# A change to a kernel

A Trainium2 kernel in raw Bass. Each change is traced through the code before it is run; then its result is given, and at the end why.

## The inputs

From the reference program:

~~~python
D_MODEL = 1024
BATCH = 1
SEQ = 256
DEPTH = 2
HEAD_DIM = 64
HGRN_WIDTH = D_MODEL // 4
HGRN_HEADS = HGRN_WIDTH // HEAD_DIM
HGRN_KEY_DIM = HEAD_DIM
HGRN_VAL_DIM = HEAD_DIM
HGRN_KEY_WIDTH = HGRN_HEADS * HGRN_KEY_DIM
HGRN_CHUNK = 64
ATTN_WIDTH = 3 * D_MODEL // 8
ATTN_HEADS = ATTN_WIDTH // HEAD_DIM
DILATED_PAIRS = ((128, 1), (512, 4), (2048, 16))
ATTN_BLOCK = 128
NUM_BUCKETS = 32
MAX_DISTANCE = 2048
SSM_WIDTH = D_MODEL - HGRN_WIDTH - ATTN_WIDTH
SSM_HEADS = SSM_WIDTH // HEAD_DIM
SSM_GROUPS = 2
SSM_STATE = 128
SSM_CONV = 4
SSM_CHUNK = 64
SSM_CONV_CH = SSM_WIDTH + 2 * SSM_GROUPS * SSM_STATE
MIX_WIDTH = HGRN_WIDTH + ATTN_WIDTH + SSM_WIDTH
IN_SIZES = (HGRN_KEY_WIDTH, HGRN_KEY_WIDTH, HGRN_WIDTH, HGRN_WIDTH, ATTN_WIDTH, ATTN_WIDTH, ATTN_WIDTH, SSM_WIDTH, SSM_CONV_CH, SSM_HEADS)
IN_COLS = 2 * HGRN_KEY_WIDTH + 2 * HGRN_WIDTH + 3 * ATTN_WIDTH + SSM_WIDTH + SSM_CONV_CH + SSM_HEADS
PEER_HEADS = 8
PEER_NKEYS = 128
PEER_DKEY = 128
def setup_inputs(seed=0):
    out = dict(first_inputs(seed))
    for name, value in second_inputs(seed + 1).items():
        if name != "x":
            out[name + "_2"] = value
    return out
def setup_inputs(seed=0):
    import zlib
    import numpy as np
    out = dict(_drawn_inputs(seed))
    spreads = {}
    factors = {'hgrn_norm_w': 5.056,
     'q_norm_w': 8.0,
     'k_norm_w': 8.0,
     'rel_bias': 2.783,
     'ssm_d': 4.402,
     'ffn_norm_w': 8.0,
     'ret_gn_2': 8.0,
     'sg_ln_2': 8.0,
     'norm_xa_2': 8.0,
     'norm_mem_2': 8.0,
     'norm_ffn_2': 3.745,
     'final_norm_2': 2.852}
    for name, (base, spread) in spreads.items():
        noise = np.random.default_rng([zlib.crc32(name.encode()), seed]).standard_normal(out[name].shape)
        drawn = base * np.exp(spread * noise) if base else spread * noise
        out[name] = jnp.asarray(drawn.astype(out[name].dtype))
    for name, factor in factors.items():
        out[name] = (out[name] * factor).astype(out[name].dtype)
    return out
~~~

## The kernel

This version passes the check below. Parts that the changes do not touch are left out, as marked.

~~~python
from collections import defaultdict
from contextlib import ExitStack, contextmanager
import numpy as np
import concourse.bass as bass
from concourse import mybir
ALU = mybir.AluOpType
ACT = mybir.ActivationFunctionType
AX = mybir.AxisListType
F32 = mybir.dt.float32
F32R = mybir.dt.float32r
U32 = mybir.dt.uint32
P = 128
T = 256
D = 1024
TT = T // P
KD = D // P
DEPTH = 2
# ... lines 18 to 30 left out
HC = PEER_HEADS * 2
CHUNK = 64
SPANS = [32, 16, 8, 4, 2, 1]
MASKED = [16, 8, 4, 2, 1]
TINY = 1e-36
# ... lines 36 to 47 stand in the diff
RET_HEADS, RET_V = 4, 128
D_FF = 2816
KF = D_FF // P
HYBRID_BLOCKS = [
    ("w_in", 0, KD, 0, 512), ("w_in", 0, KD, 512, 256), ("w_in", 0, KD, 768, 512), ("w_in", 0, KD, 1280, 512),
# ... lines 53 to 56 left out
HI_SLOTS, RAW_SLOTS, CHUNK_SIZE = 4, 8, 1024
# ... lines 58 to 103 left out
CHUNKS = second_chunks()
# ... lines 105 to 120 left out
N_COMMON = 3 * P + 16
# ... lines 122 to 124 left out
class Steps:
    def __init__(self, before=None):
        self.known = before
        self.marks, self.per, self.turns, self.semaphores = {}, {}, {}, {}
class Program:
    def __init__(self, engine, own_name, steps):
        self.e, self.own_name, self.steps = engine, own_name, steps
        self.path, self.counts, self.layer = [], defaultdict(int), None
    def count(self, name=None, stream=None):
        counted = stream or self.own_name
        self.counts[counted] += 1
        if name:
            name = self.named(name)
            assert name not in self.steps.marks, name
# ... lines 139 to 144 stand in the diff
        for l in range(n):
            self.layer = f"{name}{l}"
            yield l
        self.layer = None
    @contextmanager
    def loop(self, name, turns):
        name = self.named(name)
        base = self.counts
        self.steps.turns[name] = turns
        with self.e.Fori(0, turns) as i:
            self.path.append((name, i, base))
            self.counts = defaultdict(int)
            yield i
        for counted, n in self.counts.items():
            self.steps.per[name, counted] = n
            base[counted] += turns * n
        self.path.pop()
        self.counts = base
    def value(self, counted, loops, value, back=0):
        known = self.steps.known
        semaphore = self.steps.semaphores[counted]
        if known is None:
            return semaphore, 1
        mine = {name: i for name, i, _ in self.path}
        shared = [loop for loop, _ in loops if loop in mine]
        moving = []
        for loop, base in loops:
# ... lines 172 to 185 left out
    def at(self, name, back=0):
        if self.steps.known is None:
            return self.steps.semaphores["dma_start"], 1
        marks = self.steps.known.marks
        if self.named(name) in marks:
            return self.value(*marks[self.named(name)], back)
        last = [f"{name}@hybrid{DEPTH - 1}"]
        return self.value(*marks[next(k for k in (name, *last) if k in marks)], back)
    def mine(self, lag=0):
        loops = [(loop, base[self.own_name]) for loop, _, base in self.path]
        return self.value(self.own_name, loops, self.counts[self.own_name] - lag)
# ... lines 197 to 221 left out
        at = 2 * (T + P) + REL + n * P
# ... lines 223 to 226 left out
        at = h * (T + P)
# ... lines 228 to 230 left out
    at = 4 * (T + P)
# ... lines 232 to 237 left out
def build(nc, dram, out, steps):
    ctx = ExitStack()
    with ctx:
        def sb(name, shape, dt=F32):
            return ctx.enter_context(nc.sbuf_tensor(name, shape, dt))
        for name in ("vector", "scalar", "tensor", "pool", *(f"dma_w{n}" for n in range(RAW_SLOTS)), "dma_down0", "dma_down1", "dma_up0",
                     "dma_up1", "dma_start", "dma_const", "dma_params", "dma_bias_out", "dma_bias_in", "dma_out", "dma_spill"):
            steps.semaphores[name] = ctx.enter_context(nc.semaphore(name))
        X = sb("x_res", [P, TT, D])
        with nc.sbuf_tensor("h_t", [P, KD, T], F32) as HT:
            pass
        HT_LO = sb("h_t_lo", [P, KD, T], F32R)
        with nc.sbuf_tensor("ring_lo", [P, RAW_SLOTS, CHUNK_SIZE], F32R) as RAW_LO:
            pass
        RING = sb("ring", [P, 2, 4096])
        RAW = RING[:, :, :].rearrange("p a (b n) -> p (a b) n", n=CHUNK_SIZE)
        COMMON = sb("common_sb", [P, N_COMMON])
        with nc.sbuf_tensor("hot_second", [P, 2, GROUP, 2, 64], F32R) as HOT2:
# ... lines 256 to 258 left out
        LB = sb("lower", [P, 16])
        STAT = sb("stat", [P, 128])
        with nc.sbuf_tensor("one_hot", [P, 3072], F32) as ONE:
            pass
        with nc.sbuf_tensor("hot_first", [P, 2, GROUP, P], F32R) as HOT1, \
                nc.sbuf_tensor("hot_mask", [P, GROUP, 64], F32) as MASK:
            pass
        with ExitStack() as second:
            second.enter_context(nc.sbuf_tensor("before_ya", [P, 3 * 512], F32))
# ... lines 268 to 270 left out
        KEYS = sb("keys", [P, P])
        with nc.sbuf_tensor("arena", [P, 32768], F32) as ARENA:
            pass
        with ExitStack() as second:
            def over(name, shape, dt=F32R):
                return second.enter_context(nc.sbuf_tensor(name, shape, dt))
# ... lines 277 to 280 left out
            W_HI = over("w_hi", [P, HI_SLOTS, CHUNK_SIZE])
# ... lines 282 to 285 left out
        with nc.sbuf_tensor("out_hi", [P, OUT_SLOTS, D], F32R) as OUT_HI:
            pass
        with nc.sbuf_tensor("held_lo", [P, HELD, 512], F32R) as HELD_LO:
            pass
        DOWN_HI, DOWN_LO = sb("down_hi", [P, 2, 2 * D], F32R), sb("down_lo", [P, 2, 2 * D], F32R)
        UP_HI, UP_LO = sb("up_hi", [P, 2, 2 * D], F32R), sb("up_lo", [P, 2, 2 * D], F32R)
        with nc.sbuf_tensor("hk_t", [P, 2, T], F32) as HK, nc.sbuf_tensor("gate_parts", [P, T, 2], F32R) as PARTS, \
                nc.sbuf_tensor("held_hi", [P, 2, 512], F32R) as HELD_HI:
            pass
        HT_HI = sb("h_t_hi", [P, KD, T], F32R)
        PS = ctx.enter_context(nc.psum_tensor("ps", [P, 8, 512], F32))
# ... lines 297 to 324 left out
        (MIX, BIAS, DT, DC, CD, HANK, QKT, SUM, RISE, GRAM, CROSS, RESET), _ = carve(
            mix_at, TT * D, AT_HEADS * (T + P), 6 * T, T, TT * 64, AT_HEADS * T, 6 * T, 2 * T, 2 * T, 4 * T, 2 * T, 2 * T)
# ... lines 327 to 334 left out
        (PQ, SC, SC2, CAND, EQ, TOPV, TOPI, TOPF, BESTI, KI, KF_, BESTV, OFF), end = carve(
            after_scr, PEER_HEADS * T, TT * HC * P, HC * P, *[PEER_HEADS * 256] * 2, *[HC * TOPK] * 3, P,
            2 * P, 2 * P, TT * P, TT * P)
# ... lines 338 to 344 left out
        BESTV, OFF = (split(a, "p (t n) -> p t n", t=TT) for a in (BESTV, OFF))
# ... lines 346 to 349 left out
        G = split(ARENA[:, 0:GATES], "p (t n) -> p t n", t=T)
        (SPAR, _, MT, MK, MV, _, Z3, YA, QKVG, ZG, GT, MER, QKR, QKT2, DM, MEMW), _ = carve(
            after_scr, N_SPAR, KD * T, KD * T, KD * T, TT * D, HI_SLOTS * CHUNK_SIZE, N_Z3, 2 * T, TT * 1536,
            TT * 512, TT * 3 * D, TT * D, TT * 512, 4 * T, 4 * (T + P), DEPTH * KD)
# ... lines 354 to 357 left out
        ABC, RT, R = DM[:, 0:4 * T], SCR_[:, 2 * T:6 * T], QKR
# ... lines 359 to 362 left out
        QKVG, ZG, GT, QKR, R, VN, YC = (split(a, "p (t n) -> p t n", t=TT) for a in (QKVG, ZG, GT, QKR, R, VN, YC))
# ... lines 364 to 377 left out
        def weight_block(sp, blocks, tag, l, j):
# ... lines 379 to 381 left out
            for half in range(2):
                kk = k // 2
                first = half * kk
# ... lines 385 to 389 left out
        def peer_block(sp, which, b, slot, l, name=None):
            n = 2 * D
            if which == "down":
                ap = bass.AP(tensor=dram["peer_down"].tensor, offset=l * (NKEYS * NKEYS * D) + b * (2 * P * D),
                             ap=[[D, P], [P * D, 2], [1, D]])
                view = RING[:, slot, 0:n].rearrange("p (j n) -> p j n", j=2)
            else:
                ap = bass.AP(tensor=dram["peer_up"].tensor, offset=l * (NKEYS * NKEYS * D) + b * (2 * D),
                             ap=[[NKEYS * D, P], [1, n]])
                view = RING[:, slot, n:2 * n]
            sp.e.dma_start(view, ap).then_inc(*sp.count(name, f"dma_{which}{slot}"))
        def gate_group(n):
            return ARENA[:, n * GROUP * 64:(n + 1) * GROUP * 64].rearrange("p (j n) -> p j n", j=GROUP)
        def gate_sums(name, n):
            bank = GATE_BANKS[name][n % 2]
# ... lines 405 to 410 stand in the diff
            return (2 * SPLIT.index(b) + j) % OUT_SLOTS
        def out_slot_free(b, j):
            n = 2 * SPLIT.index(b) + j
            if n < OUT_SLOTS:
                return f"out_mm{2 * n + 1}1"
            return f"out_mm{SPLIT[(n - OUT_SLOTS) // 2]}{(n - OUT_SLOTS) % 2}"
        def held_slot(b):
            return HELD_HI[:, SPLIT.index(b) % 2, :]
        def up_raw(b, j):
            return RING[:, b % 2, (2 + j) * D:(3 + j) * D]
# ... lines 421 to 466 left out
        def product(pe, tag, blocks, j, kind, src, bank, free=(), first=True, last=True):
            _, _, k, _, w = blocks[j]
# ... lines 469 to 487 left out
        def block_pieces(block):
            _, _, _, c0, w = block
            n = TT * w // 256 if c0 < 2560 else -(-w // P)
            return [(i, i == n - 1) for i in range(n)]
        def product_piece(pe, blocks, j, kind, n):
            _, _, k, _, w = blocks[j]
# ... lines 494 to 504 left out
        def hybrid_pool(p):
            for l in p.layers("hybrid", DEPTH):
                p.e.wait_ge(*p.at("hybrid_start"))
                p.e.wait_ge(*p.mine())
                p.e.tensor_tensor(LB[:, 15:16], COMMON[:, 0:1], COMMON[:, 0:1], ALU.add).then_inc(*p.count())
# ... lines 510 to 523 left out
        def hybrid_scalar(a, l):
# ... lines 525 to 532 left out
            for t in range(TT):
                a.e.activation(HV[:, t, :], PS[:, 2 + t, 0:HG_W], ACT.Copy).then_inc(*a.count("h1_ev" if t else None))
            a.e.wait_ge(*a.at("sum"))
            a.e.activation(RISE, SUM, ACT.Exp).then_inc(*a.count())
            a.e.wait_ge(*a.at("fall64"))
            a.e.activation(W64, W64, ACT.Exp, scale=-1.0).then_inc(*a.count("decay64"))
# ... lines 539 to 544 left out
            def tokens_out(j):
                _, _, _, c0, w = HYBRID_BLOCKS[j]
# ... lines 547 to 569 left out
            for s in (0, 64):
                a.e.activation(grams[s:s + 32, :, :, s + 32:s + 64],
                               PS[s:s + 32, 6:8, :].rearrange("p i (n t) -> p i n t", t=P)[:, :, :, s + 32:s + 64],
                               ACT.Copy).then_inc(*a.count("merge32" if s else None))
# ... lines 574 to 585 left out
            a.e.activation(DT[0:SS_HEADS, 0, :], PS[0:SS_HEADS, 3, T:2 * T], ACT.Copy).then_inc(*a.count("h5_ev"))
            a.e.wait_ge(*a.at("dt_neg"))
            a.e.activation(DT[0:SS_HEADS, 3, :], DT[0:SS_HEADS, 2, :], ACT.Exp).then_inc(*a.count())
            a.e.wait_ge(*a.mine())
            a.e.activation(DT[0:SS_HEADS, 3, :], DT[0:SS_HEADS, 3, :], ACT.Ln, bias=1.0).then_inc(*a.count())
            a.e.activation(STAT[0:SS_HEADS, 56:57], hpar("a_log")[0:SS_HEADS], ACT.Exp).then_inc(*a.count("dt_log"))
# ... lines 592 to 598 left out
            for n in range(5):
                a.e.wait_ge(*a.at(f"pt{n}"))
                w = min(4, 18 - 4 * n) * P
                a.e.activation(PT.rearrange("p h k t -> p (h k t)")[:, n * 512:n * 512 + w], PS[:, 4 + n % 4, 0:w],
                               ACT.Copy).then_inc(*a.count(f"pt{n}_ev"))
# ... lines 604 to 612 left out
            a.e.activation(SCORE, SCORE, ACT.Exp).then_inc(*a.count("dec_exp"))
# ... lines 614 to 616 left out
            for j in (10, 11):
                a.e.wait_ge(*a.at(f"h{j}_mm"))
                for b in range(2):
                    h = 4 * (j - 10) + 2 * b
                    a.e.activation(PQ[:, h:h + 2, :].rearrange("p h t -> p (h t)"), PS[:, 2 * (j % 2) + b, :],
                                   ACT.Copy).then_inc(*a.count(f"h{j}_ev" if b else None))
            for t in range(TT):
                a.e.wait_ge(*a.at(f"key_mm{t}"))
                for b in range(4):
# ... lines 626 to 648 stand in the diff
                a.e.activation(to[:, slot, :], raw(which, slot), ACT.Copy).then_inc(*a.count(name))
            def up_high(b, j):
                a.e.wait_ge(*a.at(f"up_in{b}{j}"))
                a.e.wait_ge(*a.at(out_slot_free(b, j)))
                a.e.activation(OUT_HI[:, out_slot(b, j), :], up_raw(b, j), ACT.Copy).then_inc(*a.count(f"up_hi{b}{j}"))
# ... lines 654 to 660 stand in the diff
                if b:
                    for n in GROUPS_OF[b - 1]:
# ... lines 663 to 676 stand in the diff
                a.e.activation(GELU[:, b, :], PS[:, 4 + b, :], ACT.Gelu_apprx_tanh).then_inc(*a.count(name))
            def coef_high(b, name):
                a.e.activation(COEF_HI[:, b, :], GELU[:, b, :], ACT.Copy).then_inc(*a.count(name))
            a.e.wait_ge(*a.at("act_in_first"))
            a.e.wait_ge(*a.at(f"outb_gate{GROUPS_OF_TOKENS - 1}"))
            with a.loop("peer", BLOCKS // 4 - 1):
                a.e.wait_ge(*a.at("act_in0", back=1))
                a.e.wait_ge(*a.at("coef_lo0", back=1))
                gelu(0, "gelu0")
                a.e.wait_ge(*a.at("down0"))
                high("down", 0, "down_hi0")
                a.e.wait_ge(*a.at("coef0"))
                a.e.wait_ge(*a.at("out0", back=1))
                coef_high(0, "coef_hi0")
                a.e.wait_ge(*a.at("up1", back=1))
                a.e.wait_ge(*a.at("out1", back=1))
                high("up", 1, "up_hi1")
                a.e.wait_ge(*a.at("act_in1"))
                a.e.wait_ge(*a.at("coef_lo1", back=1))
# ... lines 696 to 699 left out
                a.e.wait_ge(*a.at("out1", back=1))
# ... lines 701 to 718 left out
        def hybrid_tensor(pe, l):
# ... lines 720 to 877 left out
            for t in range(TT):
                for h in range(PEER_HEADS):
                    for c in range(2):
                        r = 64 * c
                        m = pe.e.matmul(PS[:, 4 * t + 2 * c + h // 4, (h % 4) * P:(h % 4 + 1) * P],
                                        PQ[r:r + 64, h, t * P:(t + 1) * P], KEYS[r:r + 64, :], start=True, stop=True)
                m.then_inc(*pe.count(f"key_mm{t}"))
            def act_half(b, bank, j):
                for kc in range(KD):
                    m = pe.e.matmul(PS[:, bank, j * T:(j + 1) * T],
# ... lines 888 to 899 stand in the diff
                if n >= 2:
                    pe.e.wait_ge(*pe.at(f"{name}_low{n - 2}"))
                for j in range(GROUP):
                    at = j % 4 * P
# ... lines 904 to 935 stand in the diff
                        pe.e.wait_ge(*pe.at(f"held_lo{b}"))
                        pe.e.wait_ge(*pe.at(f"up_lo{b}{j}"))
                        for t in range(TT):
                            o = slice(j * T + t * P, j * T + (t + 1) * P)
                            hi, lo = held_slot(b)[:, o], HELD_LO[:, b, o]
                            for half in range(2):
                                c = slice(half * 512, (half + 1) * 512)
                                w_hi, w_lo = OUT_HI[:, out_slot(b, j), c], RAW_LO[:, 4 * (b % 2) + 2 + j, c]
                                for x, w in ((hi, w_hi), (hi, w_lo), (lo, w_hi)):
# ... lines 945 to 953 stand in the diff
            def act_in_parts(b):
                for j in range(2):
                    for kc in range(KD):
                        o = slice(j * D + kc * P, j * D + (kc + 1) * P)
                        passes = ((DOWN_HI, HT_HI), (DOWN_HI, HT_LO), (DOWN_LO, HT_HI))
# ... lines 959 to 962 left out
            def out_of_parts(b, last=False):
                for j in range(2):
                    for t in range(TT):
                        for half in range(2):
                            o = slice(j * D + half * 512, j * D + (half + 1) * 512)
                            c = slice(j * T + t * P, j * T + (t + 1) * P)
                            passes = ((COEF_HI, UP_HI), (COEF_HI, UP_LO), (COEF_LO, UP_HI))
                            for n, (x, w) in enumerate(passes):
                                m = pe.e.matmul(PS[:, 2 * t + half, :], x[:, b, c], w[:, b, o], start=False,
                                                stop=last and j == 1 and n == 2, skip_group_check=True)
# ... lines 973 to 978 stand in the diff
                pe.e.wait_ge(*pe.at("down_lo1", back=1))
                pe.e.wait_ge(*pe.at("gelu1", back=1))
                act_in_parts(1).then_inc(*pe.count("act_in1"))
                pe.e.wait_ge(*pe.at("up_lo0", back=1))
# ... lines 983 to 999 left out
        def hybrid_vector(v, l):
# ... lines 1001 to 1014 left out
            v.e.tensor_copy(STAT[:, 0:2], LB[:, l * 2 + 10:l * 2 + 12]).then_inc(*v.count())
# ... lines 1016 to 1050 left out
            for b in range(3):
                v.e.tensor_tensor(BIAS1[:, 2 * b:2 * b + 2, :],
                                  PS[:, 4 + b, :].rearrange("p (h s) -> p h s", h=2),
                                  PHASE[:, 0:T].unsqueeze(1).broadcast_to([P, 2, T]), ALU.add).then_inc(*v.count())
# ... lines 1055 to 1081 left out
            for n, span in enumerate(MASKED + [0]):
# ... lines 1083 to 1087 left out
                v.e.tensor_copy(LB[:, 14:15], COMMON[:, 0:1]).then_inc(*v.count())
# ... lines 1089 to 1222 left out
            turn_vector(v, "mx", HT, KD, hpar("mix_norm"))
            add_to_x(v, "h", HYBRID_BLOCKS, (8, 9))
            v.e.wait_ge(*v.mine())
            norm_vector(v, "n2", X)
            turn_vector(v, "n2", HT, KD, hpar("ffn_norm"))
# ... lines 1228 to 1237 stand in the diff
                    return ap.unsqueeze(2).broadcast_to([P, GROUP, w])
                if n >= 2:
                    v.e.wait_ge(*v.at(f"{name}_gate{n - 2}"))
                v.e.tensor_tensor(HOT1[:, n % 2, :, :], IOTA.unsqueeze(1).broadcast_to([P, GROUP, P]),
                                  each(HK[:, 0, at:at + GROUP], P), ALU.is_equal).then_inc(*v.count())
                v.e.wait_ge(*v.mine(1))
                v.e.tensor_tensor(MASK[:, :, :], IOTA[:, half * 64:(half + 1) * 64].unsqueeze(1).broadcast_to([P, GROUP, 64]),
                                  each(HK[:, 1, at:at + GROUP], 64), ALU.is_equal).then_inc(*v.count())
                v.e.wait_ge(*v.mine())
                v.e.tensor_tensor(HOT2[:, n % 2, :, :, :], MASK[:, :, :].unsqueeze(2).broadcast_to([P, GROUP, 2, 64]),
                                  PARTS[:, at:at + GROUP, :].bitcast(F32).unsqueeze(3).broadcast_to([P, GROUP, 2, 64]),
# ... lines 1249 to 1252 left out
                    .then_inc(*v.count(f"{name}_low{n}"))
            for n in range(GROUPS_OF_TOKENS + 2):
                if n < GROUPS_OF_TOKENS:
                    hot("gate", n, 0)
# ... lines 1257 to 1272 stand in the diff
                    v.e.wait_ge(*v.at(f"held_hi{b + 1}"))
                    v.e.tensor_tensor(HELD_LO[:, b + 1, :], act_of(b + 1), held_slot(b + 1).bitcast(F32),
                                      ALU.subtract).then_inc(*v.count(f"held_lo{b + 1}"))
                if b:
                    for n in GROUPS_OF[b - 1]:
                        gates_low("outb", n)
                if b + 1 < HELD:
                    for n in GROUPS_OF[b + 1]:
# ... lines 1281 to 1297 stand in the diff
                act = GELU[:, b, :].rearrange("p (j t) -> p j t", j=2)
                v.e.tensor_tensor(act, act, G[:, :, bass.ds(n2, 2)].rearrange("p t j -> p j t"), ALU.mult) \
                    .then_inc(*v.count(name))
            def coef_low(b, name):
                v.e.tensor_tensor(COEF_LO[:, b, :], GELU[:, b, :], COEF_HI[:, b, :].bitcast(F32), ALU.subtract) \
                    .then_inc(*v.count(name))
            with v.loop("peer", BLOCKS // 4 - 1) as i:
# ... lines 1305 to 1335 left out
        def top_keys(v, t):
            S = SC[:, t, :, :]
            v.e.wait_ge(*v.at(f"key_ev{t}"))
            def best(scores, spare, values, index, n):
                v.e.wait_ge(*v.mine())
                v.e.tensor_copy(LB[:, 14:15], COMMON[:, 0:1]).then_inc(*v.count())
# ... lines 1342 to 1344 left out
                v.e.tensor_copy(LB[:, 14:15], COMMON[:, 0:1]).then_inc(*v.count())
# ... lines 1346 to 1350 left out
                v.e.tensor_copy(LB[:, 14:15], COMMON[:, 0:1]).then_inc(*v.count())
# ... lines 1352 to 1354 left out
                v.e.tensor_copy(LB[:, 14:15], COMMON[:, 0:1]).then_inc(*v.count())
# ... lines 1356 to 1370 left out
            v.e.tensor_tensor(OFF[:, t, :].rearrange("p (h k) -> p h k", h=PEER_HEADS), BV,
                              BV[:, :, 0:1].broadcast_to([P, PEER_HEADS, TOPK]), ALU.subtract) \
                .then_inc(*v.count("best_off" if t else None))
# ... lines 1374 to 1387 left out
        def choice_gates(v):
            v.e.wait_ge(*v.at("best_exp"))
# ... lines 1390 to 1414 left out
        def load_chunk(sp, g):
            _, src, l, k0, k, c0, w = CHUNKS[g]
# ... lines 1417 to 1423 left out
        def split_scalar(a, g):
# ... lines 1425 to 1427 left out
            a.e.activation(W_HI[:, g % HI_SLOTS, :], RAW[:, g % RAW_SLOTS, :], ACT.Copy).then_inc(*a.count(f"c{g}_hi"))
        def split_vector(v, g):
            v.e.wait_ge(*v.at(f"c{g}_hi"))
            v.e.tensor_tensor(RAW_LO[:, g % RAW_SLOTS, :], RAW[:, g % RAW_SLOTS, :],
                              W_HI[:, g % HI_SLOTS, :].bitcast(F32), ALU.subtract).then_inc(*v.count(f"c{g}_lo"))
# ... lines 1433 to 1471 left out
        def norm_low(v, tag, banks, weight):
# ... lines 1473 to 1478 left out
            def low(t, half):
                o = (slice(None), slice(4 * half, 4 * half + 4), slice(t * P, (t + 1) * P))
                v.e.wait_ge(*v.at(f"{tag}_h{t}{half}"))
                v.e.tensor_tensor(HT_LO[o], HT[o], HT_HI[o].bitcast(F32), ALU.subtract) \
                    .then_inc(*v.count(f"{tag}_l{t}{half}"))
# ... lines 1484 to 1510 left out
        def second_pool(p):
# ... lines 1512 to 1515 left out
            def after(name):
                p.e.wait_ge(*p.at(name))
                p.e.wait_ge(*p.mine())
                p.e.tensor_tensor(LB[:, 15:16], COMMON[:, 0:1], COMMON[:, 0:1], ALU.add).then_inc(*p.count())
# ... lines 1520 to 1537 left out
        def second_scalar(a):
# ... lines 1539 to 1556 left out
            def mem_high(l, ready):
                for t, half in PIECES:
                    o = (slice(None), slice(4 * half, 4 * half + 4), slice(t * P, (t + 1) * P))
                    a.e.wait_ge(*a.at(ready(t, half)))
                    a.e.activation(MT_HI[o], MT[o], ACT.Copy).then_inc(*a.count(f"mt{l}_h{t}{half}"))
            for l in range(DEPTH):
# ... lines 1563 to 1590 left out
                for j in MIXED:
# ... lines 1592 to 1603 left out
                    if j == 13:
                        a.e.wait_ge(*a.at(f"conv{l}"))
                        a.e.activation(YA_HI[:, :, :], YA, ACT.Copy).then_inc(*a.count(f"ya{l}_hi"))
                    if j == 14:
                        upto(l, "s", 13, 3)
                        for t in range(TT):
                            o = (slice(None), slice(0, 4), slice(t * P, (t + 1) * P))
                            a.e.wait_ge(*a.at(f"rr{l}_m{t}"))
                            a.e.activation(BRANCH_HI[o], RT[o], ACT.Copy).then_inc(*a.count(f"rr{l}_h{t}"))
# ... lines 1613 to 1706 left out
        def second_tensor(pe):
            HEAD_IN = (HT_HI, HT_LO)
            def channels(key, bank, x=HEAD_IN, free=()):
# ... lines 1710 to 1713 left out
                hi, lo = chunk_view(g, 256, W_HI[:, g % HI_SLOTS, :]), chunk_view(g, 256, RAW_LO[:, g % RAW_SLOTS, :])
# ... lines 1715 to 1721 left out
            def tokens(key, bank, k0, first, last, x=HEAD_IN, free=()):
# ... lines 1723 to 1726 left out
                hi, lo = chunk_view(g, 512, W_HI[:, g % HI_SLOTS, :]), chunk_view(g, 512, RAW_LO[:, g % RAW_SLOTS, :])
# ... lines 1728 to 1945 left out
        def branch(pe, l, tag, half, n, bank, first, last, x, free):
# ... lines 1947 to 1950 left out
            hi, lo = chunk_view(g, 512, W_HI[:, g % HI_SLOTS, :]), chunk_view(g, 512, RAW_LO[:, g % RAW_SLOTS, :])
# ... lines 1952 to 1958 left out
        def second_vector(v):
# ... lines 1960 to 1968 left out
            def center(tag, src, dst, n, at):
# ... lines 1970 to 1972 left out
                v.e.tensor_copy(LB[:, 14:15], COMMON[:, 0:1]).then_inc(*v.count())
# ... lines 1974 to 1984 left out
                for i in range(n):
                    v.e.tensor_scalar(dst(i), src(i), MER[:, 0, 640 + 2 * i:641 + 2 * i],
                                      STAT[:, sd + i:sd + i + 1], ALU.subtract, ALU.mult).then_inc(*v.count())
# ... lines 1988 to 2012 left out
            for l in range(DEPTH):
# ... lines 2014 to 2044 left out
                v.e.tensor_tensor(WSM, spar("sg_w").rearrange("p (g n) -> p g n", g=4),
                                  tri.unsqueeze(1).broadcast_to([P, 4, P]), ALU.mult).then_inc(*v.count())
# ... lines 2047 to 2070 left out
                for t in range(TT):
                    v.e.wait_ge(*v.at(f"rq{l}_t{t}"))
                    v.e.tensor_copy(QKT2[:, :, t * P:(t + 1) * P], PS[:, 4 + t, :].rearrange("p (k n) -> p k n", k=4)) \
                        .then_inc(*v.count(f"rq{l}_{t}"))
# ... lines 2075 to 2109 left out
                for t in range(TT):
                    o = (slice(None), slice(0, 4), slice(t * P, (t + 1) * P))
                    v.e.wait_ge(*v.at(f"rr{l}_h{t}"))
                    v.e.tensor_tensor(BRANCH_LO[:, 2:6, t * P:(t + 1) * P], RT[o], BRANCH_HI[o].bitcast(F32),
                                      ALU.subtract).then_inc(*v.count(f"rr{l}_l{t}"))
# ... lines 2115 to 2134 left out
                def merged_low(half, *key):
                    upto(l, *key)
                    for t in range(TT):
                        o = (slice(None), slice(4 * half, 4 * half + 4), slice(t * P, (t + 1) * P))
                        v.e.wait_ge(*v.at(f"mg{l}_h{t}{half}"))
                        v.e.tensor_tensor(HT_LO[o], PS[:, MERGE_BANKS[half] + t, :].rearrange("p (k n) -> p k n", k=4),
                                          HT_HI[o].bitcast(F32), ALU.subtract).then_inc(*v.count(f"mg{l}_l{t}{half}"))
# ... lines 2142 to 2213 left out
        def _(eng):
# ... lines 2215 to 2217 left out
            eng.dma_start(COMMON[:, :], dram["common"]).then_inc(*sp.count(None, "dma_start"))
# ... lines 2219 to 2221 left out
            eng.dma_start(LB[:, 0:4], dram["lower_bounds"]).then_inc(*sp.count("start_in", "dma_start"))
            for l in sp.layers("hybrid", DEPTH):
                sp.e.wait_ge(*sp.at("hybrid_start"))
                for j in range(len(HYBRID_BLOCKS)):
                    weight_block(sp, HYBRID_BLOCKS, "h", l, j)
                    if j == 0:
                        sp.e.wait_ge(*sp.at("bias_mm"))
                        sp.e.dma_start(PHASE[:, 0:N_HYBRID_CONST], dram["hybrid_const"]) \
                            .then_inc(*sp.count("phase_in", "dma_const"))
# ... lines 2231 to 2245 stand in the diff
                        ap = bass.AP(tensor=dram["peer_up"].tensor, offset=l * (NKEYS * NKEYS * D) + b * (2 * D) + j * D,
                                     ap=[[NKEYS * D, P], [1, D]])
                        sp.e.dma_start(up_raw(b, j), ap).then_inc(*sp.count(f"up_in{b}{j}", f"dma_w{2 + 2 * (b % 2) + j}"))
                for b in range(2):
                    sp.e.wait_ge(*sp.at(f"out_mm{HELD - 2 + b}1"))
                    peer_block(sp, "up", HELD + b, b, l, f"up_first{b}")
                sp.e.wait_ge(*sp.at("down_lo_first0"))
                with sp.loop("peer", BLOCKS // 4 - 1) as i:
                    for b in range(2):
                        sp.e.wait_ge(*sp.at(f"down_lo{b}", back=1))
                        peer_block(sp, "down", i * 2 + (BLOCKS // 2 + 2 + b), b, l, f"down{b}")
                    sp.e.wait_ge(*sp.at("up_lo0", back=1))
# ... lines 2258 to 2266 left out
        def _(eng):
            p = Program(eng, "pool", steps)
            p.e.wait_ge(*p.at("start_in"))
            p.e.tensor_tensor(LB[:, 15:16], COMMON[:, 0:1], COMMON[:, 0:1], ALU.add).then_inc(*p.count())
# ... lines 2271 to 2275 left out
        def _(eng):
            a = Program(eng, "scalar", steps)
            a.e.wait_ge(*a.at("lower_off"))
            eng.activation(LB[:, 6:10], LB[:, 6:10], ACT.Exp).then_inc(*a.count("lower_exp"))
# ... lines 2280 to 2289 left out
        def _(eng):
# ... lines 2291 to 2299 left out
        def _(eng):
            v = Program(eng, "vector", steps)
            v.e.wait_ge(*v.at("start_in"))
            raw = LB[:, 0:4].rearrange("p (l c) -> p l c", l=DEPTH)
            off = LB[:, 6:10].rearrange("p (l c) -> p l c", l=DEPTH)
            eng.tensor_tensor(LB[:, 4:6], LB[:, 0:2], LB[:, 2:4], ALU.max).then_inc(*v.count())
# ... lines 2306 to 2309 left out
            eng.tensor_tensor(LB[:, 4:6], LB[:, 6:8], LB[:, 8:10], ALU.add).then_inc(*v.count())
            v.e.wait_ge(*v.mine())
            eng.reciprocal(LB[:, 4:6], LB[:, 4:6]).then_inc(*v.count())
# ... lines 2313 to 2316 left out
            eng.tensor_tensor(LB[:, 10:12], LB[:, 6:8], LB[:, 6:8], ALU.subtract).then_inc(*v.count())
            eng.tensor_tensor(LB[:, 12:14], LB[:, 6:8], LB[:, 8:10], ALU.add).then_inc(*v.count())
            v.e.wait_ge(*v.mine())
            eng.tensor_tensor(LB[:, 12:14], LB[:, 12:14], LB[:, 6:8], ALU.subtract).then_inc(*v.count())
# ... lines 2321 to 2363 left out
def kernel(**inputs):
# ... lines 2365 to 2373 left out
    counts = Steps()
# ... lines 2375 to 2378 left out
~~~

## The check

Each version is built for the chip and then run in the instruction-level simulator with its race detector on. The run must end, and the outputs must be finite and agree with the reference within bounds. A version can fail by a data race, a semaphore race, a deadlock, NaN or inf, wrong values, a read of memory that it has not written, or a refusal by the build. The simulator fills memory that was never written with NaN and refuses most reads of bytes that still belong to an earlier tile.

## Change 1, to the kernel above

~~~diff
--- before.py
+++ after.py
@@ -36,12 +36,13 @@
 BLOCKS = NKEYS // 2
 GROUP = 8
 GROUPS_OF_TOKENS = T // GROUP
-GATE_BANKS = {"gate": (6, 2), "outb": (6, 4)}
+GATE_BANKS = {"gate": (6, 2), "outb": (4, 6)}
 GATES = T * NKEYS // 2
 HELD = BLOCKS // 2
 WHOLE = [*range(7), 10, 14, 18, 22, 26, 30, 31]
 SPLIT = [b for b in range(HELD) if b not in WHOLE]
 OUT_SLOTS = 3
+FOLDS = [(0, 1), (1, 1)] + [(n, 2) for n in range(2, HELD, 2)]
 GROUPS_AT = [0] * 5 + [2 if b in WHOLE[7:-2] else 1 for b in range(5, HELD)]
 GROUPS_OF = [range(sum(GROUPS_AT[:b]), sum(GROUPS_AT[:b + 1])) for b in range(HELD)]
 IN2 = 3 * 256 + 2 * 256 + 2 * 512 + 512 + 3 * D
@@ -139,6 +140,9 @@
             self.steps.marks[name] = (counted, [(loop, base[counted]) for loop, _, base in self.path],
                                       self.counts[counted])
         return self.steps.semaphores[counted], 16 if stream else 1
+    def mark(self, name):
+        self.steps.marks[self.named(name)] = (self.own_name, [(loop, base[self.own_name]) for loop, _, base in self.path],
+                                              self.counts[self.own_name])
     def named(self, name):
         return f"{name}@{self.layer}" if self.layer else name
     def layers(self, name, n):
@@ -405,6 +409,8 @@
             return PS[:, bank:bank + 2, :].rearrange("p b (j i n) -> p (b j) i n", i=2, n=64)
         def raw(which, slot):
             return RING[:, slot, 0:2 * D] if which == "down" else RING[:, slot, 2 * D:4 * D]
+        def act_bank(b):
+            return b if b < 2 else 4 + b % 2
         def act_of(b):
             return ARENA[:, GATES + 512 * b:GATES + 512 * (b + 1)]
         def out_slot(b, j):
@@ -626,23 +632,21 @@
                     to = SC[:, t, :, :].rearrange("p (h c) n -> p h c n", c=2)[:, 4 * (b % 2):4 * (b % 2) + 4, b // 2, :]
                     a.e.activation(to, PS[:, 4 * t + b, :].rearrange("p (h n) -> p h n", h=4), ACT.Copy) \
                         .then_inc(*a.count(f"key_ev{t}" if b == 3 else None))
-            with a.loop("lead", BLOCKS // 8) as i:
-                for b in range(2):
-                    a.e.wait_ge(*a.at(f"lead_mm{b}"))
-                    a.e.activation(ARENA[:, bass.ds(i * 1024 + (GATES + 512 * b), 512)], PS[:, 4 + b, :],
-                                   ACT.Gelu_apprx_tanh).then_inc(*a.count(f"lead_act{b}"))
-            a.e.wait_ge(*a.at("best_off"))
-            a.e.activation(BESTV, OFF, ACT.Exp).then_inc(*a.count("best_exp"))
+            def act_out(b):
+                a.e.wait_ge(*a.at(f"act_mm{b}"))
+                a.e.activation(act_of(b), PS[:, act_bank(b), :], ACT.Gelu_apprx_tanh).then_inc(*a.count(f"act_ev{b}"))
+            for b in range(HELD // 2):
+                act_out(b)
+                if b == HELD // 2 - 3:
+                    a.e.wait_ge(*a.at("best_off"))
+                    a.e.activation(BESTV, OFF, ACT.Exp).then_inc(*a.count("best_exp"))
             def gates_out(name, n):
                 a.e.wait_ge(*a.at(f"{name}_gate{n}"))
                 a.e.activation(gate_group(n), gate_sums(name, n)[:, :, 0, :], ACT.Copy) \
                     .then_inc(*a.count(f"{name}_high{n}"))
             for i in range(BLOCKS // 4):
                 gates_out("gate", 2 * i)
-                a.e.wait_ge(*a.at(f"gate_mm{i}"))
-                at = GATES + 512 * (16 + i)
-                a.e.activation(ARENA[:, at:at + 512], PS[:, 4 + i % 2, :], ACT.Gelu_apprx_tanh) \
-                    .then_inc(*a.count(f"gate_act{i}"))
+                act_out(HELD // 2 + i)
                 gates_out("gate", 2 * i + 1)
             def high(which, slot, name):
                 to = DOWN_HI if which == "down" else UP_HI
@@ -654,7 +658,7 @@
             for b in range(HELD):
                 if b + 1 in SPLIT:
                     up_high(b + 1, 0)
-                    a.e.wait_ge(*a.at(f"fold{(b + 1) // 2}"))
+                    a.e.wait_ge(*a.at(f"fold{b + 1}"))
                     if b + 1 >= SPLIT[2]:
                         a.e.wait_ge(*a.at(f"out_mm{SPLIT[SPLIT.index(b + 1) - 2]}1"))
                     a.e.activation(held_slot(b + 1), act_of(b + 1), ACT.Copy).then_inc(*a.count(f"held_hi{b + 1}"))
@@ -663,14 +667,16 @@
                         gates_out("outb", n)
                 if b + 1 in SPLIT:
                     up_high(b + 1, 1)
+                if b == HELD - 2:
+                    a.e.wait_ge(*a.at(f"out_mm{SPLIT[-1]}1"))
+                    for slot in range(2):
+                        a.e.wait_ge(*a.at(f"down_in{HELD + slot}"))
+                        high("down", slot, f"down_hi_first{slot}")
+                if b == HELD - 1:
+                    a.e.wait_ge(*a.at(f"outb_hot{GROUPS_OF_TOKENS - 1}"))
+                    a.e.activation(HT_HI[:, :, :], HT[:, :, :], ACT.Copy).then_inc(*a.count("ht_hi"))
             for n in GROUPS_OF[HELD - 1]:
                 gates_out("outb", n)
-            a.e.wait_ge(*a.at(f"out_mm{SPLIT[-1]}1"))
-            for b in range(2):
-                a.e.wait_ge(*a.at(f"gate_in{BLOCKS // 4 - 2 + b}"))
-                high("down", b, f"down_hi_first{b}")
-            a.e.wait_ge(*a.at(f"outb_hot{GROUPS_OF_TOKENS - 1}"))
-            a.e.activation(HT_HI[:, :, :], HT[:, :, :], ACT.Copy).then_inc(*a.count("ht_hi"))
             a.e.wait_ge(*a.at("up_first0"))
             high("up", 0, "up_hi_first")
             def gelu(b, name):
@@ -888,12 +894,12 @@
                                     RING[:, b, j * D + kc * P:j * D + (kc + 1) * P], HT[:, kc, :],
                                     start=kc == 0, stop=kc == KD - 1)
                 return m
-            def out_half(b, coefficients, j):
+            def out_half(b, coefficients, j, first):
                 for t in range(TT):
                     for half in range(2):
                         at = 2 * D + j * D + half * 512
                         m = pe.e.matmul(PS[:, 2 * t + half, :], coefficients[:, t * P:(t + 1) * P],
-                                        RING[:, b, at:at + 512], start=False, stop=False, skip_group_check=True)
+                                        RING[:, b, at:at + 512], start=first, stop=False, skip_group_check=True)
                 return m
             def gates(name, n):
                 pe.e.wait_ge(*pe.at(f"{name}_hot{n}"))
@@ -904,32 +910,28 @@
                     m = pe.e.matmul(PS[:, GATE_BANKS[name][n % 2] + j // 4, at:at + P], HOT1[:, n % 2, j, :],
                                     HOT2[:, n % 2, j, :, :].rearrange("p i n -> p (i n)"), start=True, stop=True)
                 m.then_inc(*pe.count(f"{name}_gate{n}"))
-            with pe.loop("lead", BLOCKS // 8):
-                pe.e.wait_ge(*pe.at("key_ev1"))
-                for b in range(2):
-                    pe.e.wait_ge(*pe.at(f"lead_in{b}", back=1))
-                    pe.e.wait_ge(*pe.at(f"lead_act{b}", back=1))
-                    act_half(b, 4 + b, 0)
-                    act_half(b, 4 + b, 1).then_inc(*pe.count(f"lead_mm{b}"))
+            def act_block(b, *groups):
+                pe.e.wait_ge(*pe.at(f"down_in{b}"))
+                pe.e.wait_ge(*pe.at("key_ev0" if b < 2 else "key_ev1" if b < 4 else f"act_ev{b - 2}"))
+                for j in range(2):
+                    m = act_half(b % 2, act_bank(b), j)
+                    if j == 1:
+                        m.then_inc(*pe.count(f"act_mm{b}"))
+                    for n in groups[j:j + 1]:
+                        gates("gate", n)
+            for b in range(HELD // 2):
+                act_block(b)
+            for b in range(2):
+                pe.e.wait_ge(*pe.at(f"act_ev{b}"))
             pe.e.wait_ge(*pe.at("hkr"))
             for t in range(TT):
                 for c in range(3):
                     m = pe.e.transpose(PS[:, t, c * P:(c + 1) * P], HKR[:, t, c, :], IDENT)
                 m.then_inc(*pe.count(f"hk_t{t}"))
             for i in range(BLOCKS // 4):
-                b = i % 2
-                pe.e.wait_ge(*pe.at(f"gate_in{i - 2}" if i >= 2 else f"lead_in{b}"))
-                pe.e.wait_ge(*pe.at(f"gate_act{i - 2}" if i >= 2 else f"lead_act{b}"))
-                act_half(b, 4 + b, 0)
-                gates("gate", 2 * i)
-                act_half(b, 4 + b, 1).then_inc(*pe.count(f"gate_mm{i}"))
-                gates("gate", 2 * i + 1)
-            pe.e.wait_ge(*pe.at("zero"))
+                act_block(HELD // 2 + i, 2 * i, 2 * i + 1)
             pe.e.wait_ge(*pe.at(f"gate_low{GROUPS_OF_TOKENS - 1}"))
             pe.e.wait_ge(*pe.at("hk_read"))
-            for b in range(4):
-                m = pe.e.matmul(PS[:, b, :], KEYS[:, :], KEYS[:, :].unsqueeze(1).broadcast_to([P, 4, P]), start=True, stop=False,
-                                skip_group_check=True)
             for b in range(HELD):
                 for j in range(2):
                     if b in SPLIT:
@@ -945,9 +947,9 @@
                                     m = pe.e.matmul(PS[:, 2 * t + half, :], x, w, start=False, stop=False,
                                                     skip_group_check=True)
                     else:
-                        pe.e.wait_ge(*pe.at(f"fold{b // 2}"))
+                        pe.e.wait_ge(*pe.at(f"fold{b}"))
                         pe.e.wait_ge(*pe.at(f"up_in{b}{j}" if b >= 2 else f"up_in{b}"))
-                        m = out_half(b % 2, act_of(b)[:, j * T:(j + 1) * T], j)
+                        m = out_half(b % 2, act_of(b)[:, j * T:(j + 1) * T], j, b == 0 and j == 0)
                     m.then_inc(*pe.count(f"out_mm{b}{j}"))
                 for n in GROUPS_OF[b]:
                     gates("outb", n)
@@ -973,6 +975,7 @@
                 return m
             pe.e.wait_ge(*pe.at("down_lo_first1"))
             pe.e.wait_ge(*pe.at("ht_lo"))
+            pe.e.wait_ge(*pe.at(f"outb_low{GROUPS_OF_TOKENS - 2}"))
             act_in_parts(0).then_inc(*pe.count("act_in_first"))
             with pe.loop("peer", BLOCKS // 4 - 1):
                 pe.e.wait_ge(*pe.at("up_lo_first"))
@@ -1228,10 +1231,6 @@
             for t in range(TT):
                 top_keys(v, t)
             choice_gates(v)
-            v.e.wait_ge(*v.at("key_mm1"))
-            v.e.memset(KEYS[:, :], 0.0).then_inc(*v.count("zero"))
-            v.e.wait_ge(*v.mine())
-            v.e.tensor_copy(LB[:, 14:15], COMMON[:, 0:1]).then_inc(*v.count())
             def hot(name, n, half):
                 at = n * GROUP
                 def each(ap, w):
@@ -1257,16 +1256,22 @@
                 if n >= 2:
                     gates_low("gate", n - 2)
             v.e.wait_ge(*v.mine())
-            for n in range(HELD // 2):
-                act = ARENA[:, GATES + 1024 * n:GATES + 1024 * (n + 1)].rearrange("p (j t) -> p j t", t=T)
-                v.e.tensor_tensor(act, act, G[:, :, 4 * n:4 * (n + 1)].rearrange("p t j -> p j t"), ALU.mult) \
+            for n, w in FOLDS:
+                act = ARENA[:, GATES + 512 * n:GATES + 512 * (n + w)].rearrange("p (j t) -> p j t", t=T)
+                v.e.tensor_tensor(act, act, G[:, :, 2 * n:2 * (n + w)].rearrange("p t j -> p j t"), ALU.mult) \
                     .then_inc(*v.count(f"fold{n}"))
+                for k in range(1, w):
+                    v.mark(f"fold{n + k}")
             v.e.wait_ge(*v.mine())
             def up_low(b, j):
                 v.e.wait_ge(*v.at(f"up_hi{b}{j}"))
                 v.e.tensor_tensor(RAW_LO[:, 4 * (b % 2) + 2 + j, :], up_raw(b, j),
                                   OUT_HI[:, out_slot(b, j), :].bitcast(F32), ALU.subtract) \
                     .then_inc(*v.count(f"up_lo{b}{j}"))
+            def low(which, slot, name):
+                hi, lo = (DOWN_HI, DOWN_LO) if which == "down" else (UP_HI, UP_LO)
+                v.e.tensor_tensor(lo[:, slot, :], raw(which, slot), hi[:, slot, :].bitcast(F32), ALU.subtract) \
+                    .then_inc(*v.count(name))
             for b in range(HELD):
                 if b + 1 in SPLIT:
                     up_low(b + 1, 0)
@@ -1281,17 +1286,16 @@
                         hot("outb", n, 1)
                 if b + 1 in SPLIT:
                     up_low(b + 1, 1)
+                if b == HELD - 2:
+                    for slot in range(2):
+                        v.e.wait_ge(*v.at(f"down_hi_first{slot}"))
+                        low("down", slot, f"down_lo_first{slot}")
+                if b == HELD - 1:
+                    v.e.wait_ge(*v.at("ht_hi"))
+                    v.e.tensor_tensor(HT_LO[:, :, :], HT[:, :, :], HT_HI[:, :, :].bitcast(F32), ALU.subtract) \
+                        .then_inc(*v.count("ht_lo"))
             for n in GROUPS_OF[HELD - 1]:
                 gates_low("outb", n)
-            def low(which, slot, name):
-                hi, lo = (DOWN_HI, DOWN_LO) if which == "down" else (UP_HI, UP_LO)
-                v.e.tensor_tensor(lo[:, slot, :], raw(which, slot), hi[:, slot, :].bitcast(F32), ALU.subtract) \
-                    .then_inc(*v.count(name))
-            for b in range(2):
-                v.e.wait_ge(*v.at(f"down_hi_first{b}"))
-                low("down", b, f"down_lo_first{b}")
-            v.e.wait_ge(*v.at("ht_hi"))
-            v.e.tensor_tensor(HT_LO[:, :, :], HT[:, :, :], HT_HI[:, :, :].bitcast(F32), ALU.subtract).then_inc(*v.count("ht_lo"))
             v.e.wait_ge(*v.at("up_hi_first"))
             low("up", 0, "up_lo_first")
             def coef(b, n2, name):
@@ -2231,15 +2235,11 @@
                 n = len(HYBRID_BLOCKS)
                 for b in range(2):
                     sp.e.wait_ge(*sp.at(f"h{n - 2 + b}_mm"))
-                    peer_block(sp, "down", b, b, l)
+                    peer_block(sp, "down", b, b, l, f"down_in{b}")
                     peer_block(sp, "up", b, b, l, f"up_in{b}")
-                with sp.loop("lead", BLOCKS // 8) as i:
-                    for b in range(2):
-                        sp.e.wait_ge(*sp.at(f"lead_mm{b}"))
-                        peer_block(sp, "down", i * 2 + (2 + b), b, l, f"lead_in{b}")
-                for i in range(BLOCKS // 4):
-                    sp.e.wait_ge(*sp.at(f"gate_mm{i}"))
-                    peer_block(sp, "down", 18 + i, i % 2, l, f"gate_in{i}")
+                for b in range(2, HELD + 2):
+                    sp.e.wait_ge(*sp.at(f"act_mm{b - 2}"))
+                    peer_block(sp, "down", b, b % 2, l, f"down_in{b}")
                 for b in range(2, HELD):
                     for j in range(2):
                         sp.e.wait_ge(*sp.at(f"out_mm{b - 2}{j}"))
~~~

### Trace

1. Inventory, in diff order.
 - `GATE_BANKS["outb"]` swapped to (4, 6); `FOLDS` added.
 - `Program.mark` records a name without an increment; `act_bank` added.
 - Scalar: the "lead" loop and `gate_act` become `act_out(0..31)`, with `best_exp` after block 13; `fold{b + 1}` is waited on; `down_hi_first*` moves to b=30 and `ht_hi` to b=31.
 - PE: `out_half` takes `first`; `act_block` replaces the two act loops; the zero matmul is gone; a wait on `outb_low30` is added.
 - Vector: the KEYS memset, its waits and a dummy copy are gone; folds are regrouped; `down_lo_first*` and `ht_lo` move into the loop.
 - SP: one unrolled loop issues `down_in0..33`.

2. PSUM accumulator, banks 0-3. The removed `start=True` matmul zeroed them. Now `out_half(..., b == 0 and j == 0)` sets `start=True`. Block 0 is in `WHOLE`, so this path runs. Its four matmuls (t, half) hit banks 0, 1, 2, 3 once each, 512 columns on 128 partitions. The Trainium skill's PSUM page says such a matmul clears the whole bank on the quadrants written and overwrites. j=1 and blocks 1..31 use `start=False`. The sum starts clean in each layer.

3. Are banks 0-3 free by then? PE still waits for `gate_low31` (odd groups use 2-3) and `hk_read` (transposes use 0-1). Closed.

4. Act banks. Block 0 → bank 0, 1 → bank 1, 2 → 4, 3 → 5, 4 → 4, 31 → 5. Key scores occupy 0-3 for t=0 and 4-7 for t=1. Blocks 0-1 wait on `key_ev0`, 2-3 on `key_ev1`, 4 on `act_ev2`, 31 on `act_ev29`: each the last reader of its bank. Transposes into banks 0-1 come after the new waits on `act_ev0` and `act_ev1`. Gate groups use 6-7 and 2-3, already evacuated by `key_ev1`/`key_ev0`.

5. Outb in bank 4 first. Does group 0 meet act block 30 or 31? Scalar runs `act_out(31)` before `gates_out("gate", 31)`. PE passes `gate_low31`, which follows that group's evacuation, and its fold waits, before any outb group. The first group belongs to b=5. Closed.

6. RING down slots. SP waits on `act_mm{b-2}` before loading b into slot b%2, for b=2..33; PE waits on `down_in{b}`. Block 33 waits on `act_mm31`. One DMA per `dma_down` semaphore is in flight at a time. The scalar's `down_in32/33` match old indices 18+14 and 18+15.

7. Cycle over `best_off`? Scalar stops after `act_ev13`. PE block 15 needs only `act_ev13`; block 16 needs `act_ev14`. Vector needs key evacuations, already issued. No cycle.

8. Folds. (0,1), (1,1), (2,2) … (30,2): widths sum to 32. For n=2, w=2 the act slice is 1024 words as 4×256, and G columns 4:8; for n=30, 60:64. `mark("fold31")` stores the count after fold30's instruction, which writes both blocks. Scalar reads only names in `SPLIT`, all defined.

9. Overlays for the moved splits. OUT_HI is 3×4 KiB = 12 KiB; HELD_LO's pieces are 2 KiB, and both closed allocations share the start of DOWN_HI (16 KiB), DOWN_LO, UP_HI, UP_LO. SPLIT ends at 29. Scalar at b=30 waits on `out_mm291` before writing DOWN_HI, so OUT_HI and HELD_LO readers are finished; matmuls complete in program order per the skill's tensor page. DOWN_LO follows `down_hi_first`. Closed.

10. HT_HI (8 KiB) overlays HK, PARTS and HELD_HI. At b=31 it waits on `outb_hot31`, the last group that reads HK and PARTS; HELD_HI's last user, block 29, is done. HT_LO is written in place over HT after `ht_hi`; HT's last matmul was act block 31.

11. Deadlock at the tail. GROUPS_AT sums to 27+5 = 32, so group 30 belongs to b=30 and 31 to b=31. Vector at b=30: low 29, hot 31, then waits on `down_hi_first`. Scalar at b=30: high 29, then `out_mm291`, which PE issued before gate 29. PE gate 31 needs hot 31 and low 29, both before the new vector wait. Vector at b=31: low 30, `ht_hi`; scalar gives high 30 then `ht_hi`, needing only hot 31. All proceed.

12. `act_in_first` writes bank 4 while group 31 may still be read. With the swap group 31 sits in 6-7 and group 30 in 4-5; the added wait on `outb_low30` frees 4-5, bank 5 included for `act_in1`. Scalar still passes `outb_gate31` before its loop.

13. First-trip `back=1` waits are offsets from each loop's base count. `down_lo_first1` now lies further before the vector base (low 30, `ht_lo`, low 31, `up_lo_first` follow), so a value that covered it before still covers it.

14. Removed vector fence. With the memset went `wait key_mm1`, `wait_ge(*v.mine())` and a dummy copy. `hot("gate", 0, 0)` has no wait for n<2 before its HOT1 write, which reads HK. Is HK settled? HK's writes are in the unprinted part of `choice_gates`, so its last waits cannot be checked. HOT1's overlay of ONE is ordered through `hkr` and `hk_t`. The later MASK waits on `mine(1)` and HOT2 on `mine()`, so PARTS is covered whatever the ending; only HK before the first HOT1 hangs on the left-out lines.

15. KEYS. With no memset, nothing on the vector touches it; key matmuls read it as loaded, so no reader sees a changed value.

16. Weighing. Every printed new access is closed; the riskiest is `act_in_first` on bank 4 beside the outb tail, closed by `pe.e.wait_ge(*pe.at(f"outb_low{GROUPS_OF_TOKENS - 2}"))` together with the bank swap. The one residual doubt is the vector fence of step 14, where a data race on HK would be the failure if the hidden end has no wait. The forecast is a pass.

Verdict before the run: it passes the check (chance of passing: 74 in 100).

### Result

The version failed with a data race.

~~~text
RaceCondition: Single-core race (core 0)
READ(arena) without proper synchronization with prior op WRITE(arena) which is DVE instruction #795, but this READ is only synchronized with DVE instructions through #794.
Prior Instruction I-17471 : DVE TensorTensor wait:S[scalar]>=241 out=[dt.float32@arena_set+15872:[[32768, 128], [1, 512]]] in=[dt.float32@ps_set+3136:[[4096, 128], [128, 8], [1, 64]], dt.float32@arena_set+15872:[[32768, 128], [1, 512]]] op=AluOpType.add  update:S[vector]++1
Current Instruction I-17484 : DVE TensorTensor out=[dt.float32@gelu_set:[[1024, 128], [1, 512]]] in=[dt.float32@gelu_set:[[1024, 128], [1, 512]], dt.float32@arena_set:R[DVE_tmp_17489][[32768, 128], [1, 2], [64, 256]]] op=AluOpType.mult  update:S[vector]++1
~~~

## Trying a fix

The prior write starts at arena word 15872 = 31*512 and its PSUM input at 3136 = 6*512 + 64, so #795 is `gates_low("outb", 31)`. The current instruction is the multiply in `coef`, reading gates through `G`. The change moved `ht_lo` to b == HELD - 1, before the last `gates_low`, so it is #794. Before, `down_lo_first*` and `ht_lo` followed that write, so PE's wait on `ht_lo` before `act_in_first` carried it to `gelu0` and then `coef`. Now that chain ends at #794, and the new `outb_low` wait names only group 30. Queue order does not settle a VectorE write for its later read. The repair must make VectorE see #795 before `coef` reads `G`. An own wait after the last `gates_low` does so for both slots, without holding PE back.

~~~diff
--- before.py
+++ after.py
@@ -1297,4 +1297,5 @@
             for n in GROUPS_OF[HELD - 1]:
                 gates_low("outb", n)
+            v.e.wait_ge(*v.mine())
             v.e.wait_ge(*v.at("up_hi_first"))
             low("up", 0, "up_lo_first")
~~~

The new `wait_ge(*v.mine())` counts #795, so each later `coef` read of `G` follows every gate write; the `scalar` count 241 that #795 waited for covers the copied half too. The wait needs only instructions already issued, adds no increment and shifts no count, so no deadlock is expected. A second hidden race in the left-out loop lines, or in an overlay there, is the remaining risk, and it is modest. Chance of passing: 88 in 100.

The patched version passed the check.

The run confirms that one own wait removes the reported race and bares no second fault; the patched version was not run on a chip. It cures the fault. "without holding PE back" is false: the wait precedes `up_lo_first`, on which PE waits in its loop. A wait that counts #795, placed after `up_lo_first` and before the loop, would leave that subtraction unordered by it and still cover `coef`. That `coef` follows `gelu0` rests on a left-out wait.

## Why change 1 failed

The deciding rule comes from the message: program order alone does not order two vector instructions, so a later read of the arena needs a wait that counts the write. Before the change `ht_lo` stood after the last `gates_low`, and PE's wait on it covered both.

The Trainium skill's VectorE page agrees on the rule, but measured that one intervening op removes the stale read; `up_lo_first` stands between, so harm on a chip is unlikely (not run).

The trace in hindsight. No step visited the read of `G` in `coef` against the last outb write. Step 12 came nearest: it saw that group 31 may still be read when `act_in_first` starts, yet checked only PSUM banks and not the arena words that the evacuation produces. Step 10 took the moved `ht_lo` as a matter of HT overlays, and step 13 checked only that old values stay covered, and did not ask whether the waits that PE and scalar make still carried the vector's tail.

PE's wait on `up_lo_first` comes after `act_in_first`, too late for the first coefficient.

Step 16's "Every printed new access is closed" was therefore false. Its residual doubt, HK after the fence removed in step 14, is not the reported fault; the patched version drops that fence too, and passed. Step 1 also has a slip that did not matter here: the unrolled loop issues `down_in2` to `down_in33`, and `down_in0` and `down_in1` come from the loop before it.

To carry over. When a marked instruction is moved earlier on its engine, list what used to precede it, and check each later reader of those results, on the same engine too, for a wait that still covers them.
